# A change to a kernel

A Trainium2 kernel in Tile for eight cores. Each change is traced through the code before it is run; then its result is given, and at the end why.

## The inputs

From the reference program:

~~~python
D_MODEL = 2048
BATCH = 1
SEQ = 256
DEPTH = 1
DA_HEADS = 8
DA_HEAD_DIM = 64
DA_V_DIM = 2 * DA_HEAD_DIM
DA_QK_WIDTH = DA_HEADS * 2 * DA_HEAD_DIM
DA_V_WIDTH = DA_HEADS * DA_V_DIM
ROPE_THETA = 500000.0
ROPE_DIM = DA_HEAD_DIM // 4
Q_BLOCK = 128
RW_HEADS = 16
RW_HEAD_DIM = 64
RW_WIDTH = RW_HEADS * RW_HEAD_DIM
DECAY_LORA = 64
AAA_LORA = 64
GATE_LORA = 160
GN_EPS = 64e-5
N_BRANCH = 2
N_EXPERTS = 16
EXPERT_FF = 1024
CAPACITY_FACTOR = 2
RMS_EPS = 1e-6
DA_COLS = 2 * DA_QK_WIDTH + DA_V_WIDTH
RW_COLS = 3 * RW_WIDTH + 2 * DECAY_LORA + 2 * AAA_LORA + GATE_LORA
GATE_COLS = N_BRANCH * D_MODEL
IN_COLS = DA_COLS + RW_COLS + GATE_COLS
RW_SPLITS = tuple(int(v) for v in np.cumsum(
    [RW_WIDTH, RW_WIDTH, RW_WIDTH, DECAY_LORA, DECAY_LORA, AAA_LORA, AAA_LORA]))
kernel_name = "hybrid_diffattn_rwkv7_ecmoe_encoder"
~~~

The reference program's inputs, by name, type and shape, before any split over the cores:

~~~text
x: bfloat16 [1, 256, 2048]
attn_norm_g: bfloat16 [1, 2048]
w_in: bfloat16 [1, 2048, 10656]
q_norm_g: bfloat16 [1, 64]
k_norm_g: bfloat16 [1, 64]
lambda_q1: bfloat16 [1, 64]
lambda_k1: bfloat16 [1, 64]
lambda_q2: bfloat16 [1, 64]
lambda_k2: bfloat16 [1, 64]
subln_g: bfloat16 [1, 128]
shift_mu: bfloat16 [1, 3488]
w0_f: bfloat16 [1, 1024]
w2_f: bfloat16 [1, 64, 1024]
w0_b: bfloat16 [1, 1024]
w2_b: bfloat16 [1, 64, 1024]
a0_f: bfloat16 [1, 1024]
a2_f: bfloat16 [1, 64, 1024]
a0_b: bfloat16 [1, 1024]
a2_b: bfloat16 [1, 64, 1024]
g2: bfloat16 [1, 160, 1024]
k_k: bfloat16 [1, 1024]
k_a: bfloat16 [1, 1024]
r_k: bfloat16 [1, 16, 64]
ln_x_w: bfloat16 [1, 1024]
ln_x_b: bfloat16 [1, 1024]
w_branch_a: bfloat16 [1, 1024, 2048]
w_branch_b: bfloat16 [1, 1024, 2048]
w_out: bfloat16 [1, 2048, 2048]
ffn_norm_g: bfloat16 [1, 2048]
w_router: bfloat16 [1, 2048, 16]
w_gate_e: bfloat16 [1, 16, 2048, 1024]
w_up_e: bfloat16 [1, 16, 2048, 1024]
w_down_e: bfloat16 [1, 16, 1024, 2048]
~~~

## The kernel

This version passes the check below. Parts that the changes do not touch are left out, as marked.

~~~python
import numpy as np
import ml_dtypes
from concourse import mybir
import concourse.bass as bass
from concourse.libnrt import PhysicalAddress, logical_to_physical_core_id, get_dma_mask_from_physical
from concourse.kernels.custom_comms.operand import DstId, remote_transfer
AF = mybir.ActivationFunctionType
OP = mybir.AluOpType
AX = ("core_a", "core_b", "hbm")
BF = mybir.dt.bfloat16
F32 = mybir.dt.float32
XA = mybir.AxisListType.X
ALL = [list(range(8))]
CDEC = float(np.exp(-0.5))
def input_shard_spec():
    col = (None, None, AX)
    vec = (None, AX)
    spec = {n: vec for n in ("w0_f", "w0_b", "a0_f", "a0_b", "k_k", "k_a", "ln_x_w", "ln_x_b")}
    spec["r_k"] = (None, AX, None)
    for n in ("w2_f", "w2_b", "a2_f", "a2_b", "g2", "w_branch_a", "w_branch_b", "w_out"):
        spec[n] = col
    spec["w_router"] = (None, AX, None)
    for n in ("w_gate_e", "w_up_e", "w_down_e"):
        spec[n] = (None, AX, None, None)
    return spec
def _consts():
# ... lines 27 to 45 left out
    iota = np.tile(np.arange(32)[None], (128, 1))
# ... lines 47 to 54 left out
def kernel(tc, ins, outs):
    nc = tc.nc
    pid = nc.sync.partition_id()
    pidg = nc.gpsimd.partition_id()
    par, parg, part, parv = pid % 2, pidg % 2, nc.tensor.partition_id() % 2, nc.vector.partition_id() % 2
    cb_np, cf_np, rep_np, e16_np = _consts()
    cb_d, cf_d, rep_d, e16_d = (nc.inline_tensor(a, name=n) for a, n in ((cb_np, "cbt"), (cf_np, "cft"), (rep_np, "rept"), (e16_np, "e16t")))
# ... lines 62 to 64 left out
    V, S, G, PE = nc.vector, nc.scalar, nc.gpsimd, nc.tensor
    ctx = []
    def pool(name, bufs, psum=False, side=None):
        kw = {} if side is None else {"side": side}
        p = tc.psum_pool(name=name, bufs=bufs) if psum else tc.sbuf_pool(name=name, bufs=bufs, reuse_waits="tile", **kw)
        ctx.append(p)
        return p.__enter__()
    def close(p):
        i = [n for n, q in enumerate(opened) if q[1] is p][0]
        ctx.remove(opened[i][0])
        opened.pop(i)[0].__exit__(None, None, None)
    opened = []
    def open_pool(*a, **k):
        p = pool(*a, **k)
        opened.append((ctx[-1], p))
        return p
# ... lines 81 to 90 left out
    def T(shape, dt=F32, name=None, p=128, at=None):
        cnt[0] += 1
        return (at or cur[0]).tile([p] + list(shape), dt, name=name or f"t{cnt[0]}")
    def TR(shape, dt, tag, bufs, p=128):
        cnt[0] += 1
        return cur[0].tile([p] + list(shape), dt, name=f"r{cnt[0]}", tag=tag, bufs=bufs)
    def BIG(shape, dt=BF):
        cnt[0] += 1
        return res.tile([128] + list(shape), dt, name=f"b{cnt[0]}", tag="big", bufs=2)
    def PS(shape, dt=F32, p=128):
        cnt[0] += 1
        return pp.tile([p] + list(shape), dt, name=f"ps{cnt[0]}", tag="ps")
    def PF(shape, dt=F32, p=128):
        cnt[0] += 1
        return pf.tile([p] + list(shape), dt, name=f"pf{cnt[0]}", tag="pf")
    def PG(shape, dt=F32, p=128):
        cnt[0] += 1
        return pg_.tile([p] + list(shape), dt, name=f"pg{cnt[0]}", tag="pg")
    def W(shape, p=None):
        cnt[0] += 1
        return (p or wp).tile([128] + list(shape), BF, name=f"w{cnt[0]}", tag="w")
    def mm(o, l, r, start=True, stop=True, **kw):
        return PE.matmul(o, l, r, start=start, stop=stop, skip_group_check=True, **kw)
    def allgather(dst, src, pat, name):
        with tc.collective(replica_groups=ALL, shared_outs=[dst], sems=1, stream=name) as cc:
            (recv,) = cc.sems
            inc = cc.remote_dma_broadcast_einops(dst, src, remote_sem=recv, repeat=pat)
            cc.wait_inc(recv, inc, acquire=[dst])
    def pair_exchange(dst, halves, name, expected_ns):
        with tc.collective(replica_groups=ALL, shared_outs=[dst], sems=1, stream=name) as cc:
            for arm in tc.SwitchCoreId([mybir.EngineType.Pool]):
                me = arm.logical % 8
                here, there = (logical_to_physical_core_id(arm.logical - me + r, arm.node_id_4, trn_type="TRN2") for r in (me, me ^ 1))
                pa = PhysicalAddress.from_phys(there)
                cc.remote_dma_fused([remote_transfer(dst_ids=[DstId(rid=pa.rid, pnc=pa.pnc)], dma_engine_mask=get_dma_mask_from_physical(here, there), remote_sem=cc.sems[0].sem, src=halves[:, (me ^ 1) % 2], dst=dst)])
            cc.wait_inc(cc.sems[0], 16, acquire=[dst], expected_ns=expected_ns)
    cb = T([512], BF, "cb")
# ... lines 128 to 130 left out
    for tt in range(2):
# ... lines 132 to 137 left out
    NV = 14
# ... lines 139 to 142 left out
    ldg(out=gn[:, 0, :], in_=ins["attn_norm_g"][0].rearrange("(p k) -> p k", k=16))
    ldg(out=vrow[12:13, 0:32], in_=mu[:, bass.ds(pidg * 32 + 3072, 32)])
    ldg(out=vrow[12:13, 32:64], in_=mu[:, bass.ds(pidg * (-32) + 3456, 32)])
    ldg(out=vrow[9:12, :], in_=mu[0, 0:3072].rearrange("(n c) -> n c", n=3)[:, bass.ds(pidg * 128, 128)])
    for n, nm in enumerate(("w0_f", "w0_b", "a0_f", "a0_b", "k_k", "k_a")):
        ldg(out=vrow[n:n + 1, :], in_=ins[nm][:, :])
# ... lines 149 to 152 left out
    todo, small = [], []
    wt = {}
    def want(key, shape, src):
        todo.append((key, shape, src))
    hist = []
    def throttle(i, cost, depth=8):
        hist.append((i, cost))
        for n in range(len(hist) - 1, -1, -1):
            depth -= hist[n][1]
            if depth < 0:
                tc.add_manual_dep(i.ins, hist[n][0].ins.name, mybir.DependencyInfo(mybir.DependencyClass.Sync, mybir.DependencyReason.DATA), reason="few loads in flight")
                break
    def after(i, j):
        tc.add_manual_dep(i.ins, j.ins.name, mybir.DependencyInfo(mybir.DependencyClass.NoSync, mybir.DependencyReason.DATA), reason="order")
    def pump(n, p=None, tiles=()):
        for i in range(min(n, len(todo))):
            key, shape, src = todo.pop(0)
            t = tiles[i].rearrange("p (a b) -> p a b", b=shape[1]) if tiles else W(shape, p)
            parts_ = 4 if shape[1] == 128 else 2
            m = shape[0] // parts_
            for h in range(parts_):
                throttle(ld(out=t[:, m * h:m * h + m, :], in_=src[:, m * h:m * h + m]), 2)
            if small and len(todo) < ntodo - 3:
                o, src = small.pop(0)
                ld(out=o, in_=src)
            wt[key] = t
    pair_w = lambda c0: wi[:, bass.ds((pid // 2) * 256 + c0, 256)].rearrange("(p k) f -> p k f", k=16)[:, bass.ds(par * 8, 8), :]
    wlo = eS.tile([128, 24, 64], BF, name="wlo", tag="wl", bufs=1)
    for n, c0 in enumerate((pid * 32 + 6144, pid * (-32) + 6528)):
        throttle(ld(out=wlo[:, 0:16, 32 * n:32 * n + 32], in_=wi[:, bass.ds(c0, 32)].rearrange("(p k) f -> p k f", k=16)), 2)
    w2s = T([8, 128], BF, "w2s", p=32, at=eS)
    g2s = T([5, 128], BF, "g2s", p=64, at=eS)
# ... lines 185 to 187 left out
    for n in (1, 0, 2):
        if n == 1:
            want(("rw", n), [16, 128], wi[:, bass.ds(pid * 128 + 3072 + 1024 * n, 128)].rearrange("(p k) f -> p k f", k=16))
        else:
            want(("rw", n), [8, 256], pair_w(3072 + 1024 * n))
    for n in range(3):
        want(("da", n), [8, 256], pair_w(1024 * n))
    for n in range(2):
        src = wi[:, bass.ds(pid * 256 + 6560 + 2048 * n, 256)].rearrange("(p k) f -> p k f", k=16)
        for half in range(2):
            want(("g", 2 * n + half), [8, 256], src[:, 8 * half:8 * half + 8, :])
    for n, nm in enumerate(("w_branch_a", "w_branch_b")):
        want(("br", n), [8, 256], ins[nm][0].rearrange("(k p) f -> p k f", p=128))
# ... lines 201 to 210 left out
    PASS = tuple((512 * n, 512) for n in range(3)) + ((1536, 256), (1792, 256))
# ... lines 212 to 219 left out
    xsl = T([2, 256], BF, "xsl", at=eL)
    small.append((xsl[:], x[:, bass.ds(pid * 256, 256)].rearrange("(a p) f -> p a f", p=128)))
    small.append((gn[:, 1, :], ins["ffn_norm_g"][0].rearrange("(p k) -> p k", k=16)))
    wr = T([2, 16], BF, "wr", at=eL)
    small.append((wr[:], ins["w_router"][0].rearrange("(j p) e -> p j e", p=128)))
    frow = T([128], BF, "frow", p=2)
    small.append((frow[:], ins["ffn_norm_g"][0, bass.ds(pid * 256, 256)].rearrange("(j p) -> j p", p=128)))
    rep = T([8, 128], BF, "rep", p=16)
    small.append((rep[:], rep_d[:, :].rearrange("p (a b) -> p a b", b=128)))
    esel = T([2, 16], BF, "esel")
    small.append((esel[:], e16_d[bass.ds(pid * 2, 2), :].flatten().rearrange("(o f) -> o f", o=1).to_broadcast([128, 32])))
    ntodo = len(todo)
    pump(3)
# ... lines 233 to 241 left out
    ZF = [T([4, 128], BF, f"ZF{d}", at=eL) for d in range(2)]
# ... lines 243 to 255 left out
    for tt in range(2):
        for kh in range(2):
# ... lines 258 to 261 left out
            nv = (8, 4, 8, 4)[2 * tt + kh]
            vcp = V.tensor_tensor(out=o[:, 0:nv], in0=ps[:, 0:nv], in1=ngf[:, 0, 8 * kh:8 * kh + nv, None].to_broadcast([128, nv, 128]), op=OP.mult)
            for k in range(nv, 8):
                S.activation(out=o[:, k], in_=ps[:, k], func=AF.Copy, scale=ngf[:, 0, 8 * kh + k:8 * kh + k + 1])
    junk = TR([3072], BF, "jk", 1)[:, 0:2048]
    jsq = S.activation(out=junk, in_=xs[:, 0, :], func=AF.Square, accum_out=ss[:, 0:1])
# ... lines 268 to 270 left out
    V.tensor_tensor(out=ss[:, 1:2], in0=ss[:, 1:2], in1=ss[:, 2:3], op=OP.add)
    def lnrsqrt(dst, src, scale, behind=None):
        V.tensor_scalar(out=dst, in0=src, scalar1=scale, scalar2=1e-6, op0=OP.mult, op1=OP.add)
        after(S.activation(out=dst, in_=dst, func=AF.Ln), behind or lnx)
        return S.activation(out=dst, in_=dst, func=AF.Exp, scale=-0.5)
    rstd = T([2], F32, "rstd", at=res)
    sg0 = S.preload_act_table_set("sigmoid_and_others")
    after(sg0, lnrsqrt(rstd[:], ss[:, 0:2], 1.0 / 2048, ln0))
    rbp = PF([2, 128])
    for tt in range(2):
        mm(rbp[:, tt, :], rstd[:, tt:tt + 1].to_broadcast([128, 128]), identf)
    rstdB = T([256], F32, "rstdB", at=res)
    V.tensor_copy(out=rstdB[:], in_=rbp[:].rearrange("p a b -> p (a b)"))
    vps = PF([NV], BF)
    PE.transpose(vps[:], vrow[:], ident[0:NV, 0:NV])
    vc = T([NV], F32, "vc", at=res)
# ... lines 287 to 297 left out
    def mix(width, n, dst, a, b, op, behind=None):
# ... lines 299 to 303 left out
        u = TR([256], F32, "u", 2, p=width)
        ua = S.activation(out=u[:], in_=pad[:, 1:257], func=AF.Copy, scale=om)
        if behind is not None:
            after(ua, behind)
        sh = TR([256], F32, "sh", 2, p=width)
        V.tensor_tensor(out=sh[:], in0=pad[:, 0:256], in1=pad[:, 2:258], op=OP.add)
        return V.scalar_tensor_tensor(out=dst, in0=sh[:], scalar=hm, in1=u[:], op0=OP.mult, op1=OP.add)
    lom = T([256], BF, "lom", p=64)
    lops = PS([256], p=64)
    for k in range(16):
        mm(lops[:], wlo[:, k, :], xT[:, k, :], k == 0, k == 15)
    loe = mix(64, 12, lom[:], lops[:], rstdB[0:64, :], OP.mult)
    lall = xs[0:64, 0, :].rearrange("p (r t) -> p r t", r=8)
    allgather(lall, lom[:], "R p f -> S p R f", "lo")
    xTf = xT[:].rearrange("p k t -> p (k t)")
    rwp = {n: TR([2, 256], F32, "x2", 8)[:] for n in (0, 2)}
    rwr = xs[:, 1, 0:1536].bitcast(F32)
    pr, pk, pv = T([256], F32, "pr"), T([256], F32, "pk"), T([256], F32, "pv")
    def partial(n, behind=None):
        ps = PS([2, 256])
        for h in range(2):
            for k in range(8):
                i = mm(ps[:, h, :], wt["rw", n][:, k, 128 * h:128 * h + 128], xTf[:, bass.ds(part * 2048 + 256 * k, 256)], k == 0, k == 7)
                if behind is not None:
                    after(i, behind)
        if n == 0:
            after(V.tensor_tensor(out=rwp[n], in0=ps[:], in1=rstdB[:, None, :].to_broadcast([128, 2, 256]), op=OP.mult), loe)
        else:
            S.activation(out=rwp[n], in_=ps[:], func=AF.Copy)
        pair_exchange(rwr[:, 256 * n:256 * n + 256], rwp[n], f"rw{n}", 3000)
        return i
    def joined(n, dst, behind=None):
        return mix(128, 9 + n, dst[:], rwr[:, 256 * n:256 * n + 256], rwp[n].rearrange("p a t -> p (a t)")[:, bass.ds(parv * 256, 256)], OP.add, behind)
    kps = PS([256])
    for k in range(16):
        mm(kps[:], wt["rw", 1][:, k, :], xT[:, k, :], k == 0, k == 15)
    mix(128, 10, pk[:], kps[:], rstdB[:], OP.mult)
    partial(0)
    mrv, mrn = T([2, 2, 128], BF, "mrv", at=eL), T([2, 2, 128], BF, "mrn", at=eL)
    G.tensor_copy(out=mrv[:, 1, 0], in_=below)
    G.tensor_tensor(out=mrv[:, 1, 1], in0=below, in1=ident, op=OP.add)
    G.tensor_scalar(out=mrv[:, 0, 1], in0=below, scalar1=-1.0, scalar2=1.0, op0=OP.mult, op1=OP.add)
    G.tensor_tensor(out=mrv[:, 0, 0], in0=mrv[:, 0, 1], in1=ident, op=OP.subtract)
    G.tensor_scalar(out=mrn[:], in0=mrv[:], scalar1=-1.0, scalar2=None, op0=OP.mult)
    pump(3)
    b2 = lambda t: t[:, None, :].to_broadcast([128, 2, 256])
    c2 = lambda t: t.rearrange("p (c t) -> p c t", c=2)
    twd = TR([6, 256], BF, "wl", 1, p=32)
    for d in range(2):
        after(S.activation(out=twd[:, 2 * d:2 * d + 2], in_=lall[0:32, 2 * d:2 * d + 2, :], func=AF.Tanh), sg0)
    gds = T([5, 256], BF, "gds", p=64)
    S.activation(out=gds[32:64], in_=lall[32:64, 0:5, :], func=AF.Sigmoid)
    wap = [PS([2, 256]) for d in range(2)]
    for d in range(2):
        for i in range(2):
            mm(wap[d][:, 1, :], w2s[:, 4 + 2 * d + i, :], lall[0:32, 4 + 2 * d + i, :], i == 0, i == 1)
    for d in range(2):
        for i in range(2):
            mm(wap[d][:, 0, :], w2s[:, 2 * d + i, :], twd[:, 2 * d + i, :], i == 0, i == 1)
    X2 = lambda: TR([2, 256], F32, "x2", 8)
    sw, ag = X2(), X2()
    for d in range(2):
        S.activation(out=sw[:, d, :], in_=wap[d][:, 0, :], func=AF.Sigmoid, bias=vc[:, W0 + d:W0 + d + 1])
    for d in range(2):
        sga = S.activation(out=ag[:, d, :], in_=wap[d][:, 1, :], func=AF.Sigmoid, bias=vc[:, A0 + d:A0 + d + 1])
    lnx = S.preload_act_table_set("natural_log_exp_and_others")
    after(lnx, sga)
    ksq = TR([256], BF, "hs", 1)
    S.activation(out=ksq[:], in_=pk[:], func=AF.Square, scale=ck_k)
    nps = PS([256])
    pvm = partial(2, mm(nps[:], blkb, ksq[:]))
    rn = T([256], F32, "rn")
    rnm = V.tensor_scalar(out=rn[:], in0=nps[:], scalar1=1e-24, scalar2=None, op0=OP.max)
    after(S.activation(out=rn[:], in_=rn[:], func=AF.Ln), lnx)
    rne = S.activation(out=rn[:], in_=rn[:], func=AF.Exp, scale=-0.5)
    kkp = T([256], F32, "kkp")
    joined(0, pr, rne)
    Ls = T([2, 257], F32, "Ls")
    G.memset(Ls[:, :, 0:1], 0.0)
    for d in range(2):
        after(V.tensor_tensor_scan(out=Ls[:, d, 1:257], data0=onesb[:], data1=sw[:, d, :], initial=0.0, op0=OP.mult, op1=OP.add), rnm)
    fs = T([2], F32, "fs", at=eL)
    V.tensor_tensor(out=fs[:], in0=Ls[:, :, 192], in1=Ls[:, :, 64], op=OP.subtract)
    q1, q3 = X2(), X2()
    mid = lambda d: Ls[:, d, 64:193:128][:, :, None].to_broadcast([128, 2, 128])
    inc = lambda d: c2(Ls[:, d, 1:257])
    exc = lambda d: c2(Ls[:, d, 0:256])
    V.tensor_tensor(out=c2(q3[:, 0]), in0=inc(0), in1=mid(0), op=OP.subtract)
    V.tensor_tensor(out=c2(q3[:, 1]), in0=mid(1), in1=exc(1), op=OP.subtract)
    V.tensor_tensor(out=c2(q1[:, 0]), in0=mid(0), in1=exc(0), op=OP.subtract)
    V.tensor_tensor(out=c2(q1[:, 1]), in0=inc(1), in1=mid(1), op=OP.subtract)
    e1, e2, e3 = X2(), X2(), X2()
    for dst, src, sg in ((e2, q3, -1), (e3, q3, 1), (e1, q1, 1)):
        after(S.activation(out=dst[:], in_=src[:], func=AF.Exp, scale=sg * CDEC), lnx)
    fse = S.activation(out=fs[:], in_=fs[:], func=AF.Exp, scale=-CDEC)
    after(fse, lnx)
    joined(2, pv, fse)
    dap, dar = TR([2, 2, 3, 128], F32, "jk", 1), TR([2, 3, 128], F32, "wl", 1)
    for tt in range(2):
        for n0, n1 in ((0, 2), (2, 3)):
            ps = PF([n1 - n0, 2, 128])
            for n in range(n0, n1):
                for k in range(8):
                    dmm = mm(ps[:, n - n0].rearrange("p a b -> p (a b)"), xTf[:, bass.ds(part * 2048 + 256 * k + 128 * tt, 128)], wt["da", n][:, k, :], k == 0, k == 7)
                    after(dmm, pvm)
            after(S.activation(out=dap[:, :, tt, n0:n1, :].rearrange("p h n c -> p n h c"), in_=ps[:], func=AF.Copy, scale=rstd[:, tt:tt + 1]), fse)
    pair_exchange(dar[:], dap[:], "da", 4000)
    AR = T([2, 2, 2, 128], BF, "AR", at=eL)
    bt, kt = T([2, 256], BF, "bt", at=eL), T([2, 256], BF, "kt", at=eL)
    kd, tb = X2(), X2()
    for d in range(2):
        V.tensor_tensor(out=AR[:, d, :, 1, :], in0=c2(pr[:]), in1=c2(e2[:, d, :]), op=OP.mult)
        if d == 0:
            V.scalar_tensor_tensor(out=kkp[:], in0=pk[:], scalar=ck_k, in1=rn[:], op0=OP.mult, op1=OP.mult)
        V.tensor_tensor(out=tb[:, d], in0=ag[:, d], in1=kkp[:], op=OP.mult)
        V.tensor_tensor(out=bt[:, d], in0=tb[:, d], in1=e3[:, d], op=OP.mult)
        V.tensor_tensor(out=AR[:, d, :, 0, :], in0=c2(kkp[:]), in1=c2(e1[:, d, :]), op=OP.mult)
    G.tensor_scalar(out=kd[:], in0=ag[:], scalar1=ck_a, scalar2=oka[:], op0=OP.mult, op1=OP.add)
    G.tensor_tensor(out=kd[:], in0=kd[:], in1=b2(pk), op=OP.mult)
    ksum, bon = T([256], F32, "ksum"), T([256], BF, "bon")
    G.tensor_tensor(out=ksum[:], in0=kd[:, 0, :], in1=kd[:, 1, :], op=OP.add)
    G.tensor_tensor(out=ksum[:], in0=ksum[:], in1=pr[:], op=OP.mult)
    G.tensor_tensor(out=kt[:], in0=kd[:], in1=e3[:], op=OP.mult)
    S.activation(out=bon[:], in_=ksum[:], func=AF.Copy, scale=crk)
    bgp = PG([2, 256])
    mm(bgp[:, 0], blkb, bon[:])
    bv = T([256], F32, "bv", at=eL)
    S.activation(out=bv[:], in_=bgp[:, 0], func=AF.Copy)
    bvi = G.tensor_tensor(out=bv[:], in0=bv[:], in1=pv[:], op=OP.mult)
    for i in range(5):
        mm(bgp[:, 1], g2s[32:64, i, :], gds[32:64, 4 - i, :], i == 0, i == 4)
    gg = T([256], F32, "gg", at=eL)
    S.activation(out=gg[:], in_=bgp[:, 1], func=AF.Copy)
    cur[0] = eL
    qk = TR([2, 4, 64], F32, "a2", 4)
    va = T([2, 128], BF, "va")
    dao = dap[:].rearrange("p a t n c -> p (a t n c)")[:, bass.ds(parg * 768, 768)].rearrange("p (t n c) -> p t n c", t=2, n=3)
    after(G.tensor_tensor(out=qk[:].rearrange("p t (n a) c -> p t n (a c)", n=2), in0=dar[:, :, 0:2, :], in1=dao[:, :, 0:2, :], op=OP.add), bvi)
    after(G.tensor_tensor(out=va[:], in0=dar[:, :, 2, :], in1=dao[:, :, 2, :], op=OP.add), bvi)
    pump(3)
    cur[0] = eS
    graw = res.tile([128, 2, 2, 256], BF, name="graw")
    gstate = {"n": 0}
    def gates(m, behind=None):
        for i in range(gstate["n"], min(gstate["n"] + m, 64)):
            n, j, k = i // 32, i // 16 % 2, i % 16
            if k == 0:
                gstate["ps"] = PG([256])
            w = mm(gstate["ps"][:], wt["g", 2 * n + k // 8][:, k % 8, 128 * j:128 * j + 128], xT[:, k, :], k == 0, k == 15)
            if behind is not None:
                after(w, behind)
            if k == 15:
                S.activation(out=graw[:, n, j, :], in_=gstate["ps"][:], func=AF.Copy)
                G.tensor_tensor(out=graw[:, n, j, :], in0=graw[:, n, j, :], in1=rstdB[:], op=OP.mult)
        gstate["n"] = min(gstate["n"] + m, 64)
    m0t = cm[:, 0:256].rearrange("p (d t) -> p d t", d=2)
    mlv = cm[:, 256:1024].rearrange("p (l d t) -> p l d t", l=6, d=2)
    ATb, ATk, M, MT, ZT = {}, {}, {}, {}, {}
    def amat(src, d, h):
        r = slice(64 * h, 64 * h + 64)
        ps = PS([2, 2, 128])
        for g in range(2):
            c = d ^ g
            mm(ps[:, g], src[r, d, 128 * c:128 * c + 128], AR[r, d, c, :, :])
        return ps
    for d in range(2):
        MT[d], M[d] = T([4, 128], BF, f"MT{d}", at=eL), T([4, 128], BF, f"M{d}", at=eL)
        aps = [amat(bt, d, h) for h in range(2)]
        gates((4, 2)[d])
        for h in range(2):
            ATb[d, h] = T([2, 2, 128], BF, at=eL)
            V.tensor_tensor(out=ATb[d, h][:, :, 0, :], in0=aps[h][:, :, 0, :], in1=mrn[:, d, 0, None, :].to_broadcast([128, 2, 128]), op=OP.mult)
            o = MT[d][:, 2 * h:2 * h + 2, :]
            V.tensor_tensor(out=o, in0=ATb[d, h][:, :, 0, :], in1=m0t[:, d, None, :].to_broadcast([128, 2, 128]), op=OP.mult)
            V.tensor_tensor(out=o, in0=o, in1=ident[:, None, :].to_broadcast([128, 2, 128]), op=OP.add)
        for h in range(2):
            S.activation(out=ATb[d, h][:, :, 1, :], in_=aps[h][:, :, 1, :], func=AF.Copy)
        ps = PS([4, 128], BF)
        for n in range(4):
            pt_ = PE.transpose(ps[:, n, :], MT[d][:, n, :], ident)
        gates(4, pt_)
        S.activation(out=M[d][:], in_=ps[:], func=AF.Copy)
    cur[0] = eL
    qsq = TR([8, 64], F32, "a2", 4)
    qk8 = qk[:].rearrange("p a b c -> p (a b) c")
    qsi = G.tensor_tensor(out=qsq[:], in0=qk8, in1=qk8, op=OP.mult)
    bcp = PF([384])
    mm(bcp[:], onesb[0:1, 0:128], brow[:].rearrange("p a b -> p (a b)"))
    S.activation(out=bcv[:].rearrange("p a b -> p (a b)"), in_=bcp[:], func=AF.Copy)
    lam = T([4], F32, "lam")
    lpr = T([2, 64], F32, "lpr")
    V.tensor_tensor(out=lpr[:], in0=bcv[:, 2:6, :].rearrange("p (a b) c -> p a b c", b=2)[:, :, 0, :], in1=bcv[:, 2:6, :].rearrange("p (a b) c -> p a b c", b=2)[:, :, 1, :], op=OP.mult)
    V.tensor_reduce(out=lam[:, 0:2], in_=lpr[:], axis=XA, op=OP.add)
    after(S.activation(out=lam[:, 0:2], in_=lam[:, 0:2], func=AF.Exp), lnx)
    V.tensor_tensor(out=lam[:, 2:3], in0=lam[:, 1:2], in1=lam[:, 0:1], op=OP.subtract)
    V.tensor_scalar(out=lam[:, 3:4], in0=lam[:, 2:3], scalar1=-0.2, scalar2=None, op0=OP.add)
    cur[0] = eS
    def keys(d, behind):
        for h in range(2):
            ATk[d, h] = T([2, 2, 128], BF, at=eL)
            S.activation(out=ATk[d, h][:], in_=amat(kt, d, h)[:], func=AF.Copy)
            after(G.tensor_tensor(out=ATk[d, h][:], in0=ATk[d, h][:], in1=mrv[:, d, None, :, :].to_broadcast([128, 2, 2, 128]), op=OP.mult), behind)
    for d in range(2):
        for h in range(2):
            G.tensor_tensor(out=ATb[d, h][:, :, 1, :], in0=ATb[d, h][:, :, 1, :], in1=mrn[:, d, 1, None, :].to_broadcast([128, 2, 128]), op=OP.mult)
    pvb = TR([256], BF, "hs", 1)
    S.activation(out=pvb[:], in_=pv[:], func=AF.Copy)
    vtp = PF([2, 128], BF)
    for c in range(2):
        PE.transpose(vtp[:, c, :], pvb[:, 128 * c:128 * c + 128], ident)
    vt = T([2, 128], BF, "vt", at=eL)
    S.activation(out=vt[:], in_=vtp[:], func=AF.Copy)
    bkp = PF([2, 2, 128], BF)
    for d in range(2):
        PE.transpose(bkp[:, d, 0, :], bt[:, d, 128 * d:128 * d + 128], ident)
        PE.transpose(bkp[:, d, 1, :], kt[:, d, 128 * d:128 * d + 128], ident)
    bktok = T([2, 2, 128], BF, "bktok", at=eL)
    S.activation(out=bktok[:, :, 0, :], in_=bkp[:, :, 0, :], func=AF.Copy, scale=-1.0)
    S.activation(out=bktok[:, :, 1, :], in_=bkp[:, :, 1, :], func=AF.Copy)
    cur[0] = eL
    es = [TR([2, 256], F32, "a2", 4) for n in range(2)]
    nmx, sm = T([2, 2], F32, "nmx"), T([2, 2], F32, "sm")
    sps = {}
    qn = T([2, 4, 64], BF, "qn")
    def normalise(va_, ta):
        qss = T([8], F32, "qss")
        after(V.tensor_reduce(out=qss[:], in_=qsq[:], axis=XA, op=OP.add), va_)
        qrs = T([8], F32, "qrs")
        V.tensor_scalar(out=qrs[:], in0=qss[:], scalar1=1.0 / 64, scalar2=1e-6, op0=OP.mult, op1=OP.add)
        after(S.activation(out=qrs[:], in_=qrs[:], func=AF.Ln), ta)
        S.activation(out=qrs[:], in_=qrs[:], func=AF.Exp, scale=-0.5)
        G.tensor_tensor(out=qk8, in0=qk8, in1=qrs[:, :, None].to_broadcast([128, 8, 64]), op=OP.mult)
        xr = T([2, 4, 16], F32, "xr")
        for tt in range(2):
            b4 = lambda t: t.rearrange("p (a b) c -> p a b c", a=2)
            G.tensor_tensor(out=b4(qn[:, tt]), in0=b4(qk[:, tt]), in1=bcv[:, 0:2, None, :].to_broadcast([128, 2, 2, 64]), op=OP.mult)
            G.tensor_tensor(out=b4(xr[:, tt]), in0=b4(qk[:, tt, :, 0:16]), in1=bcv[:, 0:2, None, 0:16].to_broadcast([128, 2, 2, 16]), op=OP.mult)
        cosb = cs[:, :, None, 0:8].to_broadcast([128, 2, 4, 8])
        sinb = cs[:, :, None, 8:16].to_broadcast([128, 2, 4, 8])
        x1, x2 = xr[:, :, :, 0:8], xr[:, :, :, 8:16]
        ra, rb, rc, rd = (T([2, 4, 8], F32) for _ in range(4))
        G.tensor_tensor(out=ra[:], in0=x1, in1=cosb, op=OP.mult)
        G.tensor_tensor(out=rb[:], in0=x2, in1=sinb, op=OP.mult)
        G.tensor_tensor(out=rc[:], in0=x2, in1=cosb, op=OP.mult)
        G.tensor_tensor(out=rd[:], in0=x1, in1=sinb, op=OP.mult)
        G.tensor_tensor(out=qn[:, :, :, 0:8], in0=ra[:], in1=rb[:], op=OP.subtract)
        G.tensor_tensor(out=qn[:, :, :, 8:16], in0=rc[:], in1=rd[:], op=OP.add)
    def queries(behind, ta):
        qtp = PF([2, 2, 128], BF)
        for tt in range(2):
            for n in range(2):
                after(PE.transpose(qtp[:, n, tt, :], qn[:, tt, 2 * n:2 * n + 2, :].rearrange("p a b -> p (a b)"), ident), behind)
        after(S.activation(out=qT[:], func=AF.Copy, in_=qtp[:].rearrange("p a b c -> p a (b c)")), ta)
    def scores(n, behind):
        r = slice(64 * n, 64 * n + 64)
        sps[n] = sp = PF([2, 256])
        for tt in range(2):
            after(mm(sp[:, tt, :], qT[r, 0, 128 * tt:128 * tt + 128], qT[r, 1, :]), behind)
        V.tensor_reduce(out=nmx[:, n, :], in_=sp[:], axis=XA, op=OP.max)
        V.tensor_scalar(out=nmx[:, n, :], in0=nmx[:, n, :], scalar1=-0.125, scalar2=None, op0=OP.mult)
    def expo(n, behind):
        for tt in range(2):
            after(S.activation(out=es[n][:, tt, :], in_=sps[n][:, tt, :], func=AF.Exp, bias=nmx[:, n, tt:tt + 1], scale=0.125, accum_out=sm[:, n, tt:tt + 1]), behind)
    qT = T([2, 256], BF, "qT")
    def halves(t, l, k):
        return t.rearrange("p n (q two b) -> p n q two b", two=2, b=1 << l)[:, :, :, k, :]
    p4 = lambda t, l: t.rearrange("p n (q b) -> p n q b", b=1 << l)
    def sums(l, d):
        ZT[l, d] = ZF[d] if l == 6 else TR([4, 64], BF, f"z{d}", 2)
        zp = PS([4, 64])
        mh = halves(M[d][:], l, d)
        for n in range(4):
            i = mm(zp[:, n, :], ATb[d, n // 2][:, n % 2, 0, :], mh[:, n])
        zh = halves(ZT[l, d][:], l, d) if l == 6 else p4(ZT[l, d][:], l)
        V.tensor_tensor(out=zh, in0=p4(zp[:], l), in1=p4(mlv[:, l - 1, d, None, :].to_broadcast([128, 4, 64]), l), op=OP.mult)
        return i
    def join(l, d):
        mh = halves(M[d][:], l, d)
        mp = PS([4, 64])
        for n in range(4):
            i = mm(mp[:, n, :], MT[d][:, n, :], ZT[l, d][:, n, :])
        return i, V.tensor_tensor(out=mh, in0=p4(mp[:], l), in1=mh, op=OP.add)
    def flip(l, d):
        th = halves(MT[d][:], l, 1 - d)
        tp = PS([4, 64])
        ih = halves(ident[:, None, :], l, 1 - d)
        for n in range(4):
            if l < 6:
                i = mm(tp[:, n, :], M[d][:, n, :], ih[:, 0])
            else:
                mm(tp[:, n, :], ZT[l, d][:, n, :], th[:, n], True, False)
                i = mm(tp[:, n, :], ident, th[:, n], False, True)
        return i, S.activation(out=th, in_=p4(tp[:], l), func=AF.Copy)
    for d in range(2):
        zi = sums(1, d)
    keys(0, qsi)
    for l in range(1, 7):
        if l < 6:
            for d in range(2):
                mi, ma = join(l, d)
                gates((1, 3)[d], mi)
        for d in range(2):
            if l < 6:
                sums(l + 1, d)
            ti, tc_ = flip(l, d)
            gates(1, ti)
        if l == 1:
            keys(1, qsi)
# ... lines 612 to 618 left out
    U = {}
    Sst = None
    yps = PS([256])
    def outputs(g):
        for h in range(2):
            r = slice(64 * h, 64 * h + 64)
            for c in range(2):
                o = yps[r, 128 * c:128 * c + 128]
                if g == 0:
                    for d in range(2):
                        mm(o, vt[:, c, r], ATk[d, h][:, d ^ c, 1, :], d == 0 and c == 0, False)
                    mm(o, U[0][:, h, c, :], ATb[c, h][:, 0, 1, :], False, False)
                else:
                    d = 1 - c
                    mm(o, Sst[r, d, :], AR[r, d, c, 1, :], False, False)
                    mm(o, U[1][:, h, d, :], ATb[d, h][:, 1, 1, :], False, True)
    for g in range(2):
        wps = [PS([2, 64]) for h in range(2)]
        wsb = T([2, 2, 64], BF)
        for h in range(2):
            r = slice(64 * h, 64 * h + 64)
            for d in range(2):
                mm(wps[h][:, d, :], ATk[d, h][:, g, 0, :], vt[:, d ^ g, r], True, g == 0)
                if g == 1:
                    mm(wps[h][:, d, :], AR[r, d, d ^ g, 0, :], Sst[r, d, :], False, True)
            if h == 1:
                gates(2)
            wc = V.tensor_copy(out=wsb[:, h], in_=wps[h][:])
        ups = PS([2, 2, 64])
        for h in range(2):
            for d in range(2):
                ui = mm(ups[:, h, d, :], MT[d][:, 2 * h + g, :], wsb[:, h, d, :])
        gates(2, ui)
        u = T([2, 2, 64], BF)
        V.tensor_copy(out=u[:], in_=ups[:])
        U[g] = u
        if g == 0:
# ... lines 656 to 662 left out
            Sst = T([2, 64], BF, "Sst")
            sti = V.tensor_tensor(out=Sst[:], in0=sp[:], in1=fs[:, :, None].to_broadcast([128, 2, 64]), op=OP.mult)
        if g == 0:
            outputs(0)
# ... lines 667 to 671 left out
    y, ybf = T([256], F32, "y"), T([256], BF, "ybf")
    S.activation(out=ybf[:], in_=yps[:], func=AF.Copy)
    V.tensor_copy(out=y[:], in_=yps[:])
    mps = PS([256])
    mi_ = mm(mps[:], blkm, ybf[:])
    gates(3, mi_)
    yc, ysq, sd = T([256], F32, "yc"), T([256], BF, "ysq"), T([256], F32, "sd")
    V.tensor_tensor(out=yc[:], in0=y[:], in1=mps[:], op=OP.subtract)
    S.activation(out=ysq[:], in_=yc[:], func=AF.Square)
    vps2 = PS([256])
    vi_ = mm(vps2[:], blkm, ysq[:])
    gates(3, vi_)
    pump(4)
    after(S.activation(out=sd[:], in_=vps2[:], func=AF.Ln, bias=eps_gn[:]), lnx)
    sde = S.activation(out=sd[:], in_=sd[:], func=AF.Exp, scale=-0.5)
    V.tensor_tensor(out=yc[:], in0=yc[:], in1=sd[:], op=OP.mult)
    V.tensor_scalar(out=yc[:], in0=yc[:], scalar1=clnw, scalar2=clnb, op0=OP.mult, op1=OP.add)
# ... lines 689 to 693 left out
    V.reciprocal(out=sm[:], in_=sm[:])
    V.tensor_tensor(out=sm[:, 1, :], in0=sm[:, 1, :], in1=lam[:, 3:4].to_broadcast([128, 2]), op=OP.mult)
    atp = PF([2, 2, 128], BF)
    aa = T([2, 256], BF, "aa")
    for tt in range(2):
        S.activation(out=es[1][:, tt, :], in_=es[1][:, tt, :], func=AF.Copy, scale=sm[:, 1, tt:tt + 1])
        V.scalar_tensor_tensor(out=aa[:, tt, :], in0=es[0][:, tt, :], scalar=sm[:, 0, tt:tt + 1], in1=es[1][:, tt, :], op0=OP.mult, op1=OP.add)
        for kt_ in range(2):
            PE.transpose(atp[:, kt_, tt, :], aa[:, tt, 128 * kt_:128 * kt_ + 128], ident)
    aT = T([2, 2, 128], BF, "aT")
    S.activation(out=aT[:], in_=atp[:], func=AF.Copy)
    op_ = PF([2, 128])
    for tt in range(2):
        for kt_ in range(2):
            mm(op_[:, tt, :], aT[:, kt_, tt, :], va[:, kt_, :], kt_ == 0, kt_ == 1)
    oa = T([2, 128], F32, "oa")
    V.tensor_copy(out=oa[:], in_=op_[:])
    osq = T([2, 128], F32, "osq")
    oss = T([2], F32, "oss")
    for tt in range(2):
        S.activation(out=osq[:, tt, :], in_=op_[:, tt, :], func=AF.Square, accum_out=oss[:, tt:tt + 1])
    ors = T([2], F32, "ors")
    ore = lnrsqrt(ors[:], oss[:], 1.0 / 128)
    on = T([2, 128], BF, "on")
    V.tensor_tensor(out=on[:], in0=oa[:], in1=ors[:, :, None].to_broadcast([128, 2, 128]), op=OP.mult)
    otp = PF([2, 128], BF)
    for tt in range(2):
        PE.transpose(otp[:, tt, :], on[:, tt, :], ident)
    ya = T([256], BF, "ya")
    sg8 = T([1], F32, "sg8")
    V.tensor_scalar(out=sg8[:], in0=vc[:, 13:14], scalar1=0.8, scalar2=None, op0=OP.mult)
    S.activation(out=ya[:], in_=otp[:].rearrange("p a b -> p (a b)"), func=AF.Copy, scale=sg8[:])
    allgather(yaall, ya[:], "R p f -> S p R f", "ya")
    gates(64)
    fps = PF([2], BF)
    PE.transpose(fps[:], frow[:], ident[0:2, 0:2])
    fcol = T([2], F32, "fcol")
    V.tensor_copy(out=fcol[:], in_=fps[:])
    wrg = T([2, 16], F32, "wrg", at=res)
    V.tensor_tensor(out=wrg[:], in0=wr[:], in1=fcol[:, :, None].to_broadcast([128, 2, 16]), op=OP.mult)
    xtp = PF([2, 256], BF)
    for tt in range(2):
        for j in range(2):
            PE.transpose(xtp[:, j, 128 * tt:128 * tt + 128], xsl[:, tt, 128 * j:128 * j + 128], ident)
    xslT = T([2, 256], BF, "xslT", at=res)
    S.activation(out=xslT[:], in_=xtp[:], func=AF.Copy)
    def warm(n, lhs, rhs, behind=None):
        keep = PG([256], p=lhs.shape[-1])
        for i in range(n):
            w = mm(keep[:], lhs, rhs)
            if behind is not None:
                after(w, behind)
# ... lines 746 to 758 left out
    m1, m2 = TR([2, 256], F32, "L2", 4), TR([2, 256], F32, "L2", 4)
    for n, src, md in ((1, yball, m2), (0, yaall, m1)):
        for j in range(2):
            ps = PS([256])
            for r_ in range(8):
                mm(ps[:], wt["br", n][:, r_, 128 * j:128 * j + 128], src[:, r_, :], r_ == 0, r_ == 7)
            V.tensor_tensor(out=md[:, j, :], in0=ps[:], in1=gt[:, n, j, :], op=OP.mult)
            if n == 0:
# ... lines 767 to 772 left out
    for j in range(2):
        ps = PS([256])
        for kk in range(16):
            mm(ps[:], wt["wo", kk // 8][:, kk % 8, 128 * j:128 * j + 128], mall[:, kk // 2, kk % 2, :], kk == 0, kk == 15)
        V.tensor_tensor(out=hT[:, j, :], in0=ps[:], in1=xslT[:, j, :], op=OP.add)
        S.activation(out=hsq[:, j, :], in_=hT[:, j, :], func=AF.Square)
    spare = BIG([2, 2048])
    pl = T([2, 17], F32, "pl")
    lps = PF([2, 17])
    for tt in range(2):
        ts = slice(128 * tt, 128 * tt + 128)
# ... lines 784 to 788 left out
    hTb, hb = TR([2, 256], BF, "L1", 3), TR([2, 256], BF, "L1", 3)
    S.activation(out=hTb[:], in_=hT[:], func=AF.Copy)
    htp = PS([2, 256], BF)
    for tt in range(2):
# ... lines 793 to 806 left out
    lgt = T([2, 16], F32, "lgt")
    V.tensor_tensor(out=lgt[:], in0=lg[:, :, 0:16], in1=rs[:, :, None].to_broadcast([128, 2, 16]), op=OP.mult)
    lmx = T([2], F32, "lmx")
    V.tensor_reduce(out=lmx[:], in_=lgt[:], axis=XA, op=OP.max)
    V.tensor_scalar(out=lmx[:], in0=lmx[:], scalar1=-1.0, scalar2=None, op0=OP.mult)
    lsm = T([2], F32, "lsm")
    for tt in range(2):
        rex = S.activation(out=lgt[:, tt, :], in_=lgt[:, tt, :], func=AF.Exp, bias=lmx[:, tt:tt + 1], accum_out=lsm[:, tt:tt + 1])
    V.reciprocal(out=lsm[:], in_=lsm[:])
    V.tensor_tensor(out=lgt[:], in0=lgt[:], in1=lsm[:, :, None].to_broadcast([128, 2, 16]), op=OP.mult)
    own4, own = T([2, 2, 16], F32, "own4"), T([2, 2], F32, "own")
    V.tensor_tensor(out=own4[:], in0=lgt[:, :, None, :].to_broadcast([128, 2, 2, 16]), in1=esel[:, None].to_broadcast([128, 2, 2, 16]), op=OP.mult)
    V.tensor_reduce(out=own[:], in_=own4[:], axis=XA, op=OP.add)
    rows = PS([2, 256])
    for e in range(2):
        for tt in range(2):
            aft = mm(rows[:, e, 128 * tt:128 * tt + 128], own[:, tt, e:e + 1].to_broadcast([128, 128]), identf)
    warm(20, xslT[:, 0, 0:128], xslT[:, 1, :], aft)
    cnt3 = T([2, 2, 3], F32, "cnt3")
    V.memset(cnt3[:], 0.0)
    for tt in range(2):
# ... lines 828 to 837 left out
    oh = T([4, 32], F32, "oh")
    V.tensor_tensor(out=oh[:], in0=iota32[:, None, :].to_broadcast([128, 4, 32]), in1=pm[:].rearrange("p a b -> p (a b)")[:, :, None].to_broadcast([128, 4, 32]), op=OP.is_equal)
    oh4 = oh[:].rearrange("p (a b) c -> p a (b c)", a=2)
    sel = T([2, 64], BF, "sel")
    V.tensor_tensor(out=sel[:], in0=oh4, in1=rs[:, :, None].to_broadcast([128, 2, 64]), op=OP.mult)
    xe = TR([16, 64], BF, "L2", 4)
    for q in range(2):
        ps = PS([8, 64])
        for kq in range(8):
            k = 8 * q + kq
            for tt in range(2):
                lhs = hall[:, tt].rearrange("p r f -> p (r f)").rearrange("t (p k) -> t k p", k=16)[:, k, :]
                mm(ps[:, kq, :], lhs, sel[:, tt, :], tt == 0, tt == 1)
        V.tensor_tensor(out=xe[:, 8 * q:8 * q + 8, :], in0=ps[:], in1=ngf[:, 1, 8 * q:8 * q + 8, None].to_broadcast([128, 8, 64]), op=OP.mult)
    pmb = T([4], BF, "pmb")
    V.tensor_scalar(out=pmb[:], in0=pm[:].rearrange("p a b -> p (a b)"), scalar1=64.0, scalar2=None, op0=OP.min)
# ... lines 854 to 856 left out
    for tt in range(2):
        V.tensor_tensor(out=goh[:, tt], in0=oh[:, None, 2 * tt:2 * tt + 2, :].to_broadcast([128, 2, 2, 32]), in1=own[:, tt, None, :, None].to_broadcast([128, 2, 2, 32]), op=OP.mult)
    gcol = T([1], F32, "gcol")
    posm = T([256], BF, "posm", p=16)
    C = T([8, 256], BF, "C")
    def combination(step, behind):
# ... lines 863 to 874 left out
        elif step < 6:
# ... lines 876 to 879 left out
            V.tensor_scalar(out=C[:, 2 * q:2 * q + 2, :], in0=pcs[:], scalar1=slotc, scalar2=None, op0=OP.is_equal)
    pg, pu = PF([512]), PF([512])
    for kk in range(8):
        for k2 in range(2):
            k = 2 * kk + k2
            for m, ps in (("g", pg), ("u", pu)):
                for fh in range(2):
                    for e in range(2):
                        j = 2 * fh + e
                        gi = mm(ps[32 * j:32 * j + 32, :], xe[:, k, 32 * e:32 * e + 32], wt[m, e, kk][:, k2, 512 * fh:512 * fh + 512], k == 0, k == 15, tile_position=(0, 32 * j))
        pump(4)
        if kk > 0:
            combination(kk - 1, gi)
    sg = TR([512], F32, "L2", 4)
    S.activation(out=sg[:], in_=pg[:], func=AF.Silu)
# ... lines 895 to 901 left out
    def down(p_, behind):
        c0, w = PASS[p_]
        m, hw = 2048 // w, w // 2
        yp = PF([hw])
        for kt_ in range(8):
            fh, c = kt_ // 4, kt_ % 4
            for dh in range(2):
                for e in range(2):
                    j = 2 * dh + e
                    i = mm(yp[32 * j:32 * j + 32, :], hdT[:, c, 64 * fh + 32 * e:64 * fh + 32 * e + 32], wt["d", p_, e, kt_ // m][:, kt_ % m, hw * dh:hw * dh + hw], kt_ == 0, kt_ == 7, tile_position=(0, 32 * j))
                    if behind is not None:
                        after(i, behind)
        pump(16 // m)
        ye = T([hw], BF, f"ye{p_}")
        S.activation(out=ye[:], in_=yp[:], func=AF.Copy, scale=gcol[:])
        yeall = W([8, hw])
        allgather(yeall[:], ye[:], "R p f -> S p R f", f"ye{p_}")
        return yeall, i
    def combine(p_, yeall, behind, halves=(0, 1)):
        c0, w = PASS[p_]
        hw = w // 2
        for tt in halves:
# ... lines 924 to 945 left out
~~~

## The check

Each version is built for the chip and then run in the instruction-level simulator with its race detector on. The run must end, and the outputs must be finite and agree with the reference within bounds. A version can fail by a data race, a semaphore race, a deadlock, NaN or inf, wrong values, a read of memory that it has not written, or a refusal by the build. The simulator fills memory that was never written with NaN and refuses most reads of bytes that still belong to an earlier tile. Tile gives a tile its slot at its first write; tiles of one tag take their slots in the order in which the code first writes them, while other ready work may be reordered; a deadlock over slots is found when the kernel is built. The race detector takes semaphore waits and drains, with what follows from them, as order. Queue order serves between TensorE's matmuls and transposes, except in the row-tile case below; on another engine it does not order a compute instruction's write after an earlier compute instruction's read, whatever the distance. It also counts as data races, when nothing orders them, two engines on one PSUM bank and 32-partition quadrant, reads included; two matmuls from different row tiles of one tiling mode into one bank and quadrant; and two Pool instructions in which different Q7 cores both read or both write the same 16 partitions, the cores being counted from each operand's start partition. A wait on an engine's compute instruction covers its earlier compute instructions. Most reads of SBUF or PSUM bytes last written under another tensor's name are refused, padding included.

## Change 1, to the kernel above

~~~diff
--- before.py
+++ after.py
@@ -399,15 +399,14 @@
     after(fse, lnx)
     joined(2, pv, fse)
     dap, dar = TR([2, 2, 3, 128], F32, "jk", 1), TR([2, 3, 128], F32, "wl", 1)
-    for tt in range(2):
-        for n0, n1 in ((0, 2), (2, 3)):
-            ps = PF([n1 - n0, 2, 128])
-            for n in range(n0, n1):
-                for k in range(8):
-                    dmm = mm(ps[:, n - n0].rearrange("p a b -> p (a b)"), xTf[:, bass.ds(part * 2048 + 256 * k + 128 * tt, 128)], wt["da", n][:, k, :], k == 0, k == 7)
-                    after(dmm, pvm)
-            after(S.activation(out=dap[:, :, tt, n0:n1, :].rearrange("p h n c -> p n h c"), in_=ps[:], func=AF.Copy, scale=rstd[:, tt:tt + 1]), fse)
-    pair_exchange(dar[:], dap[:], "da", 4000)
+    def da(tt, n0, n1, behind):
+        ps = PF([n1 - n0, 2, 128])
+        for n in range(n0, n1):
+            for k in range(8):
+                after(mm(ps[:, n - n0].rearrange("p a b -> p (a b)"), xTf[:, bass.ds(part * 2048 + 256 * k + 128 * tt, 128)], wt["da", n][:, k, :], k == 0, k == 7), behind)
+        after(S.activation(out=dap[:, :, tt, n0:n1, :].rearrange("p h n c -> p n h c"), in_=ps[:], func=AF.Copy, scale=rstd[:, tt:tt + 1]), fse)
+    da(0, 0, 2, pvm)
+    da(0, 2, 3, pvm)
     AR = T([2, 2, 2, 128], BF, "AR", at=eL)
     bt, kt = T([2, 256], BF, "bt", at=eL), T([2, 256], BF, "kt", at=eL)
     kd, tb = X2(), X2()
@@ -459,17 +458,20 @@
     m0t = cm[:, 0:256].rearrange("p (d t) -> p d t", d=2)
     mlv = cm[:, 256:1024].rearrange("p (l d t) -> p l d t", l=6, d=2)
     ATb, ATk, M, MT, ZT = {}, {}, {}, {}, {}
+    ami = [None]
     def amat(src, d, h):
         r = slice(64 * h, 64 * h + 64)
         ps = PS([2, 2, 128])
         for g in range(2):
             c = d ^ g
-            mm(ps[:, g], src[r, d, 128 * c:128 * c + 128], AR[r, d, c, :, :])
+            ami[0] = mm(ps[:, g], src[r, d, 128 * c:128 * c + 128], AR[r, d, c, :, :])
         return ps
     for d in range(2):
         MT[d], M[d] = T([4, 128], BF, f"MT{d}", at=eL), T([4, 128], BF, f"M{d}", at=eL)
         aps = [amat(bt, d, h) for h in range(2)]
-        gates((4, 2)[d])
+        da(1, 2 * d, 2 + d, ami[0])
+        if d == 1:
+            pair_exchange(dar[:], dap[:], "da", 4000)
         for h in range(2):
             ATb[d, h] = T([2, 2, 128], BF, at=eL)
             V.tensor_tensor(out=ATb[d, h][:, :, 0, :], in0=aps[h][:, :, 0, :], in1=mrn[:, d, 0, None, :].to_broadcast([128, 2, 128]), op=OP.mult)
~~~

### Trace

1. The diff, hunk by hunk.
 - Hunk 1a: the loop filling `dap` becomes `da(tt, n0, n1, behind)`. It takes one `PF` tile per call and reads `xTf` and `wt["da", n]`. The matmuls follow `behind`, and the evacuation writes `dap[:, :, tt, n0:n1, :]`.
 - Hunk 1b: only `da(0, 0, 2, pvm)` and `da(0, 2, 3, pvm)` remain at the old place. `pair_exchange(dar[:], dap[:], "da", 4000)` is removed there.
 - Hunk 2a: `ami = [None]`; `amat` stores its last matmul in `ami[0]`.
 - Hunk 2b: `gates((4, 2)[d])` in the `MT`/`M` loop gives way to `da(1, 2 * d, 2 + d, ami[0])`.
 - Hunk 2c: on `d == 1` the `pair_exchange` for "da" is issued.

2. Arguments of the moved calls. For d=0, `da(1, 0, 2, ...)` covers n=0,1. For d=1, `da(1, 2, 3, ...)` covers n=2. Together with the two `tt=0` calls, all of tt in {0,1} and n in {0,1,2} is written once, as before. The PF shape is [2, 2, 128] F32 = 2048 bytes, one bank, or [1, 2, 128] = 1024 bytes. Each matmul writes 256 columns, and k runs 0 to 7 with start at 0 and stop at 7. The second group in a bank starts only after the first group's eight matmuls, so its start flag clears bits of a finished sum. Arithmetic and indices are unchanged.

3. `ami[0]`: is it None at any use? `aps = [amat(bt, d, h) for h in range(2)]` runs just before each `da(1, ...)` call, so it holds the h=1, g=1 matmul. The later `keys` calls only overwrite it. Both ends of the edge are TensorE instructions, the earlier one traced first, so no cycle arises from it.

4. The removed `gates` calls. `gates` counts up to 64, and the later `gates(64)` finishes whatever is left. Six fewer early steps only move six matmuls later. `gstate["ps"]` is created at k=0 in any case, and the next call, `gates(4, pt_)`, begins at i=0. No step is lost.

5. Weight slots. The third printed `pump(3)` now comes in code before the last readers of `wt["da", n]`. Those tiles would be released after their last reads in the two `da(1, ...)` calls. Whether a new `W` tile needs a "da" slot that early depends on `wp`'s buffer count, which is in left-out lines. The order of the `want` calls puts the three "rw" tiles ahead of the "da" tiles, and their last readers also come ahead of the `da` matmuls, so those slots are freed first. No conflict can be shown from the printed lines.

6. Now the readers of what the exchange delivers. In the unchanged text between the two hunks stand:
 `dao = dap[:].rearrange(...)[:, bass.ds(parg * 768, 768)]...`
 `after(G.tensor_tensor(out=qk[:]..., in0=dar[:, :, 0:2, :], in1=dao[:, :, 0:2, :], op=OP.add), bvi)`
 `after(G.tensor_tensor(out=va[:], in0=dar[:, :, 2, :], in1=dao[:, :, 2, :], op=OP.add), bvi)`
 These come after `gg` and before `graw`, hence before the `MT`/`M` loop. Did the diff move them? Hunk 1 ends near `kd, tb = X2(), X2()`, and hunk 2 opens at `m0t = ...`. Neither contains these lines, so they stay ahead of hunk 2's exchange.

7. What has been written when they are traced?
 - `dar`: its only printed writer is `pair_exchange(dar[:], dap[:], "da", 4000)`, which now comes later in program order. Nothing has written `dar` under that name.
 - `dap`: `da(0, ...)` wrote tt=0 for both halves. `da(1, 0, 2, ...)` and `da(1, 2, 3, ...)` come later, so tt=1 is unwritten.
 Both Pool adds read all of `dar` between them, and both tt of the core's own half of `dap`.

8. Could the dependency tracking reorder this into the intended order? Dependencies follow the order in which instructions are traced. A read traced before a write is a write-after-read case: the later writer waits for the reader, not the reverse. So the exchange is held behind the two adds, and the `da(1, ...)` evacuations into `dap` are held behind them too. `after(..., bvi)` orders the adds only behind an earlier Pool instruction and supplies no data. No semaphore wait on the exchange's arrival precedes the adds: `cc.wait_inc(cc.sems[0], 16, acquire=[dst], ...)` sits inside the moved call.

9. What do those bytes hold? `dar` is [2, 3, 128] F32 = 2*3*128*4 = 3072 bytes, tag "wl" with one buffer. `wlo` is 24*64*2 = 3072 bytes under the same tag, and `twd` is 6*256*2 = 3072 bytes on 32 partitions. If `dar` stands on that slot at the read, partitions 0 to 31 carry `twd`, and the rest carry the `wlo` data or never-written bytes. `dap` is 2*2*3*128*4 = 6144 bytes on tag "jk". Its tt=1 part of half 0 is bytes 1536 to 3071. The printed `junk` is 3072 BF = 6144 bytes, and its `[:, 0:2048]` view covers bytes 0 to 4095, so on a core with `parg` = 0 these bytes were last written under the name of `junk`. Half 1's tt=1 part, 4608 to 6143, lies outside the printed view. Either way no byte read there was written under the right name.

10. Might the failure be met at the build instead? `dar` takes its slot at its first write, and here a read is traced first. The builder may reject a read of a tile that has no writer, or stall over its slot; the printed lines do not say. The fault itself is a read of unwritten memory on every schedule, since `dar` has no earlier writer at all.

11. Remaining places. After the loop, `qsq` and `normalise` consume `qk`, and the attention product consumes `va`. Both were formed from the early adds and are never recomputed, so the late exchange does not mend them. `cc.remote_dma_fused` would then send a complete `dap`, but too late for its readers. The evacuation after `fse` is a ScalarE-to-ScalarE edge with an earlier instruction, which closes.

12. Weighing. The indices, `ami` and the gate count all close. The finding is the two Pool adds left ahead of the moved exchange and the moved tt=1 halves. They read `dar` before any write, and half of their share of `dap` before any write, whatever the schedule. The check should refuse this as a read of memory never written or still holding another tile's data. A build-time refusal or a slot deadlock is the less likely way for the same fault to show.

Verdict before the run: it reads memory that it has not written, or goes out of bounds (chance of passing: 3 in 100).

### Result

The version read memory that it had not written, or went out of bounds.

~~~text
concourse.bass_interp.WorkerFailure: Worker process crashed during simulation: 4 (exit code 1), 5 (exit code 1), 8 (exit code 1)
Worker 4 raised RuntimeError: Attempt to read data for sbuf tensor r103_1554 (id: 95) accessed memory that's potentially conflicting with
- wlo_147 (line 180, id: 11)
- r80_955 (line 96, id: 76)
(The other workers' errors are in this exception's `raised`, and on stderr.)
~~~

## Trying a fix

Steps 6 to 9 found this fault. Worker 4 names r103_1554 (id 95), likely `dar`: it conflicts with wlo_147 (line 180, id 11) and r80_955 (line 96, id 76), likely `twd`, its two predecessors on tag "wl". The adds must follow the moved exchange.

~~~diff
--- before.py
+++ after.py
@@ -438,6 +438,4 @@
     va = T([2, 128], BF, "va")
     dao = dap[:].rearrange("p a t n c -> p (a t n c)")[:, bass.ds(parg * 768, 768)].rearrange("p (t n c) -> p t n c", t=2, n=3)
-    after(G.tensor_tensor(out=qk[:].rearrange("p t (n a) c -> p t n (a c)", n=2), in0=dar[:, :, 0:2, :], in1=dao[:, :, 0:2, :], op=OP.add), bvi)
-    after(G.tensor_tensor(out=va[:], in0=dar[:, :, 2, :], in1=dao[:, :, 2, :], op=OP.add), bvi)
     pump(3)
     cur[0] = eS
@@ -473,4 +471,6 @@
         if d == 1:
             pair_exchange(dar[:], dap[:], "da", 4000)
+            after(G.tensor_tensor(out=qk[:].rearrange("p t (n a) c -> p t n (a c)", n=2), in0=dar[:, :, 0:2, :], in1=dao[:, :, 0:2, :], op=OP.add), bvi)
+            after(G.tensor_tensor(out=va[:], in0=dar[:, :, 2, :], in1=dao[:, :, 2, :], op=OP.add), bvi)
         for h in range(2):
             ATb[d, h] = T([2, 2, 128], BF, at=eL)
~~~

The adds are now traced after all four `da` calls and after the exchange, whose `acquire=[dst]` makes them wait for `dar`. `qk` is still written before `qsq`, so the order on tag "a2" holds, and no tile is added. The weight loads keep their places, which the build already accepted. The remaining risk is an ordering or slot fault among left-out lines that the first failure hid. Chance of passing: 88 in 100.

The patched version passed the check.

The run confirms the cause and the patch: with both adds behind the exchange, the check passes. The patched version was not run on a chip. It cures the fault and keeps the moved `da(1, ...)` calls, adding no order beyond what the data needs; Pool work queued behind the adds may wait with them for the exchange. The names in the message fit the printed code: `wlo`, `twd` and `dar` are its tiles of tag "wl", and `dar` is the 23rd numbered tile after `twd`, as 103 is after 80, if the left-out lines of `mix` take no numbered tile. No other printed place needs mending.

## Why change 1 failed

The deciding rule comes from the tools' source: `cc.wait_inc` by default holds no engine; this core's reads and writes of the `acquire=` buffer traced after it wait for the count, and those traced before it do not. Before the change, the same adds stood after the full `dap` loop and the exchange, which protected them. A chip would be harmed (not run): nothing in the program makes the adds wait for the data, and the sums feed `qn` and the attention product without being recomputed.

The trace in hindsight. The trace's verdict was right. Steps 6 and 7 decided it. Step 9 named the tag-"wl" tiles, which fit the message; its tile sizes recount correctly. It is inexact on what partitions 0 to 31 hold: the printed code writes only `twd[:, 0:4]`, the first 2048 of its 3072 bytes, so the last 1024 were not written by `twd`. Step 5 rested on `wp`'s left-out buffer count; the patched version keeps that `pump(3)` before the `da(1, ...)` calls and passes, so the doubt closes. Step 10's alternative, a build refusal or stall, is settled by a failure in simulation. The second fault named, `dap` for `tt` = 1 read before writing, is not in the printed message, and it is absent from the patched version, whose adds follow both `da(1, ...)` calls.

To carry over. When a receive or its producing calls move later in a Tile kernel, list each read of the destination or of the source tile that needs the new data, and check that it still comes after them in code order, because `acquire=` guards only accesses traced later, and Tile makes a read wait only for writes traced before it.
